# A change to a kernel

A Trainium2 kernel in Tile for eight cores. Each change is traced through the code before it is run; then its result is given, and at the end why.

## The inputs

From the reference program:

~~~python
D_MODEL = 1024
BATCH = 1
SEQ = 512
DEPTH = 1
NORM_EPS = 1e-6
D_FF = 2816
ATTN_HEAD_DIM = 64
ATTN_HEADS_PER_GROUP = 4
ATTN_GROUPS = ((128, 1), (512, 4), (2048, 16))
N_ATTN_GROUPS = 3
ATTN_WIDTH = N_ATTN_GROUPS * ATTN_HEADS_PER_GROUP * ATTN_HEAD_DIM
ATTN_OUT_WIDTH = ATTN_HEADS_PER_GROUP * ATTN_HEAD_DIM
ROPE_THETA = 500000.0
ROPE_DIM = ATTN_HEAD_DIM // 4
RWKV_HEAD_DIM = 64
RWKV_WIDTH = D_MODEL
RWKV_HEADS = RWKV_WIDTH // RWKV_HEAD_DIM
DECAY_LORA = 64
ICLR_LORA = 64
GATE_LORA = 160
RWKV_GN_EPS = 64e-5
RWKV_STREAM = 3 * RWKV_WIDTH + DECAY_LORA + ICLR_LORA + GATE_LORA
IN_COLS = 3 * ATTN_WIDTH + RWKV_STREAM + 2 * D_MODEL
kernel_name = 'hybrid_dilated_attn_rwkv7_macaron'
_drawn_inputs = setup_float32
def setup_float32(seed: int = 0) -> dict:
    key = jax.random.key(0)
    ks = iter(jax.random.split(key, 40))
    f32 = jnp.float32
    def nrm(shape, scale):
        return jax.random.normal(next(ks), shape, f32) * scale
    def gain(shape):
        return 1.0 + 0.05 * jax.random.normal(next(ks), shape, f32)
    L, D, F = DEPTH, D_MODEL, D_FF
    RW, H, N = RWKV_WIDTH, RWKV_HEADS, RWKV_HEAD_DIM
    return {
        'x': nrm((BATCH, SEQ, D), 1.0),
        'ffn1_norm': gain((L, D)),
        'ffn1_w_gate': nrm((L, D, F), D ** -0.5),
        'ffn1_w_up': nrm((L, D, F), D ** -0.5),
        'ffn1_w_down': nrm((L, F, D), F ** -0.5),
        'mix_norm': gain((L, D)),
        'w_in': nrm((L, D, IN_COLS), D ** -0.5),
        'gate_bias': nrm((L, 2 * D), 0.1),
        'attn_w_up': nrm((L, ATTN_OUT_WIDTH, D), ATTN_OUT_WIDTH ** -0.5),
        'rwkv_mu': jax.random.uniform(next(ks), (L, RWKV_STREAM), f32),
        'rwkv_w0': jax.random.uniform(next(ks), (L, RW), f32, -6.0, -1.0),
        'rwkv_w2': nrm((L, DECAY_LORA, RW), 0.1 * DECAY_LORA ** -0.5),
        'rwkv_a0': nrm((L, RW), 0.1),
        'rwkv_a2': nrm((L, ICLR_LORA, RW), 0.1 * ICLR_LORA ** -0.5),
        'rwkv_g2': nrm((L, GATE_LORA, RW), GATE_LORA ** -0.5),
        'rwkv_k_k': 0.85 + 0.05 * jax.random.normal(next(ks), (L, RW), f32),
        'rwkv_k_a': gain((L, RW)),
        'rwkv_r_k': nrm((L, H, N), 0.1),
        'rwkv_ln_w': gain((L, RW)),
        'rwkv_ln_b': nrm((L, RW), 0.02),
        'rwkv_w_out': nrm((L, RW, D), RW ** -0.5),
        'w_o': nrm((L, D, D), D ** -0.5),
        'ffn2_norm': gain((L, D)),
        'ffn2_w_gate': nrm((L, D, F), D ** -0.5),
        'ffn2_w_up': nrm((L, D, F), D ** -0.5),
        'ffn2_w_down': nrm((L, F, D), F ** -0.5),
        'final_norm': gain((D,)),
    }
def setup_float32(seed=0):
    import zlib
    import numpy as np
    out = dict(_drawn_inputs(seed))
    spreads = {}
    factors = {'gate_bias': 4.987,
     'rwkv_w2': 8.0,
     'rwkv_a0': 4.375,
     'rwkv_a2': 4.751,
     'rwkv_k_k': 4.424,
     'rwkv_k_a': 3.643,
     'rwkv_ln_w': 4.351,
     'rwkv_ln_b': 8.0,
     'ffn2_norm': 2.961}
    for name, (base, spread) in spreads.items():
        noise = np.random.default_rng([zlib.crc32(name.encode()), seed]).standard_normal(out[name].shape)
        drawn = base * np.exp(spread * noise) if base else spread * noise
        out[name] = jnp.asarray(drawn.astype(out[name].dtype))
    for name, factor in factors.items():
        out[name] = (out[name] * factor).astype(out[name].dtype)
    return out
def setup_inputs():
    return {k: jnp.asarray(v).astype(jnp.bfloat16) for k, v in setup_float32(0).items()}
~~~

## The kernel

This version passes the check below. Parts that the changes do not touch are left out, as marked.

~~~python
import numpy as np
import concourse.bass as bass
from concourse import mybir
FP = mybir.dt.float32
BF = mybir.dt.bfloat16
AF = mybir.ActivationFunctionType
OP = mybir.AluOpType
ALL = ("core_a", "core_b", "hbm")
GROUPS = [list(range(8))]
DBG_NAMES = []
DBG = False
S, D, F = 512, 1024, 2816
# ... lines 13 to 15 left out
EXPM05 = float(np.exp(-0.5))
# ... lines 17 to 33 left out
def _constants():
# ... lines 35 to 67 left out
    inv = 500000.0 ** (-np.arange(half) * (2.0 / 16))
    def rope(pos):
        ang = pos[None, :].astype(np.float64) * inv[:, None]
        c = np.ones((64, len(pos)))
        s = np.zeros((64, len(pos)))
        c[0:8] = c[8:16] = np.cos(ang)
        s[0:8] = s[8:16] = np.sin(ang)
        return np.concatenate([c, c], 0), np.concatenate([s, s], 0)
# ... lines 76 to 80 left out
    for h in range(2):
# ... lines 82 to 84 left out
        for r in (2 * h, 2 * h + 1):
# ... lines 86 to 91 left out
            ms.append(np.where(np.concatenate([m0, m1, m2], 1), 0.0, -1e30))
        percore.append(np.concatenate([c, s] + ms, 1))
    return _bf16(main), offs, _bf16(np.stack(percore))
def kernel(tc, ins, outs):
    nc = tc.nc
    V, A, T, G, SP = nc.vector, nc.scalar, nc.tensor, nc.gpsimd, nc.sync
# ... lines 98 to 103 left out
    LNEXP = "natural_log_exp_and_others"
    def dbg(name, ap):
        if DBG:
            t = nc.dram_tensor("dbg_" + name, list(ap.shape), ap.dtype)
            DBG_NAMES.append("dbg_" + name)
            SP.dma_start(out=t[tuple(slice(None) for _ in ap.shape)], in_=ap)
    ET = mybir.EngineType
    def after(inst, *others, sync=False):
        cls = mybir.DependencyClass.Sync if sync else mybir.DependencyClass.NoSync
        for o in others:
            tc.add_manual_dep(inst.ins, o.ins.name, mybir.DependencyInfo(cls, mybir.DependencyReason.SCHED_ONLY), reason="order")
        return inst
    from contextlib import ExitStack
    with ExitStack() as es:
        sb = es.enter_context(tc.sbuf_pool(name="sb", bufs=1))
        wk = es.enter_context(tc.sbuf_pool(name="wk", bufs=2))
        ps = es.enter_context(tc.psum_pool(name="ps", bufs=1))
        pcur = [sb]
        def st(shape, dt, name, tag=None, pool=None):
            return (pool or pcur[0]).tile(shape, dt, name=name, tag=tag or name)
        def scope(name):
            return tc.sbuf_pool(name=name, bufs=1, reuse_waits="tile")
        def pj(shape=(128, 512), dt=FP):
            return ps.tile(list(shape), dt, name="pj", tag="pj", bufs=3)
        def pkk(shape=(128, 512), dt=FP):
            return ps.tile(list(shape), dt, name="pkk", tag="pkk", bufs=1)
        def ph(H, shape=(128, 512), dt=FP):
            return ps.tile(list(shape), dt, name=f"ph{H}", tag=f"ph{H}", bufs=2)
        pid = SP.partition_id()
        pidg = G.partition_id()
# ... lines 134 to 139 stand in the diff
        xn = st([128, 4, 1024], BF, "xn", pool=p1p)
        idb = st([128, 256], BF, "idb")
        A.dma_start(out=idb[:], in_=cid_d[:, :])
        ident = idb[:, 0:128]
        blk = idb[:, 128:256]
        grow = st([8, 128], BF, "grow", pool=p1p)
        A.dma_start(out=grow[:], in_=ins["ffn1_norm"][0].rearrange("(a b) -> a b", a=8))
# ... lines 147 to 152 left out
        SP.dma_start(out=xo[:], in_=xf.rearrange("(n p) d -> p n d", p=128)[:, :, bass.ds(pid * 128, 128)])
        vrow = st([32, 128], BF, "vrow")
        vidx = {}
        G.memset(vrow[:], 0.0)
        def vload(names, ap, n=128):
            i = len(vidx)
            for q, nm in enumerate(names):
                vidx[nm] = i + q
            G.dma_start(out=vrow[i:i + len(names), 0:n], in_=ap)
        for nm in ("mix_norm", "rwkv_w0", "rwkv_a0", "rwkv_k_k", "rwkv_k_a", "rwkv_ln_w", "rwkv_ln_b", "ffn2_norm"):
# ... lines 163 to 165 left out
        vload(["mu_r", "mu_k", "mu_v"], mu3[:, bass.ds(pidg * 128, 128)])
        vload(["gbA", "gbR"], ins["gate_bias"][0].rearrange("(a b) -> a b", a=2)[:, bass.ds(pidg * 128, 128)])
        vload(["mu_l0", "mu_l1"], ins["rwkv_mu"][0, 3072:3328].rearrange("(a b) -> a b", a=2))
        vload(["mu_l2"], ins["rwkv_mu"][0:1, 3328:3360], 32)
        def load_down(name, src, pool, deps=None):
            w = st([128, 3, 8, 128], BF, name, pool=pool)
            v = src.rearrange("(r f) d -> f r d", r=8)
            for i, (o, n) in enumerate(PIECES):
# ... lines 174 to 183 left out
        w_lora = st([128, 8, 288], BF, "w_lora")
        SP.dma_start(out=w_lora[:], in_=win[:, :, C_L:C_L + 288])
        w_rkv = st([128, 3, 8, 128], BF, "w_rkv")
        SP.dma_start(out=w_rkv[:, 0], in_=win[:, :, bass.ds(pid * 128 + C_K, 128)])
        def mm(out, lhsT, rhs, start=True, stop=True):
            return T.matmul(out, lhsT=lhsT, rhs=rhs, start=start, stop=stop)
        eps = st([128, 4], FP, "eps")
        for i, e in enumerate((EPS, GN_EPS, 4 * EPS, 10.0 * float(np.log(2.0)))):
            V.memset(eps[:, i:i + 1], e)
        def rsqrt(out, in_, ei, scale=1.0):
# ... lines 194 to 196 left out
        def coll(bufs, sems):
            return tc.collective(replica_groups=GROUPS, shared_outs=bufs, sems=sems)
        def send(cc, sem, out, in_, pat=PAT):
            inc = cc.remote_dma_broadcast_einops(out, in_, remote_sem=sem, repeat=pat)
            cc.wait_inc(sem, inc, acquire=[out])
# ... lines 202 to 232 left out
        def ffn_hidden(cc, sems, halls, h, wgu, rsb, tag, first, mid=None):
            sit = iter(sems)
# ... lines 235 to 265 left out
        def send_ss(cc, sem, x, ssall, n=512):
            sq = wk.tile([128, 512], BF, name="sq", tag="sq")
# ... lines 268 to 274 left out
            send(cc, sem, ssall, sso[:, 0:n], "R p f -> S (R p) f")
            return last
        def token_rs(ssall, out, n=512):
            pb = ph(0)
            mm(pb[:, 0:n], ones16[:], ssall[:, 0:n])
            t = wk.tile([128, 512], FP, name="lnrs", tag="f32", bufs=2)
            a = A.activation(t[:, 0:n], pb[:, 0:n], AF.Ln, bias=eps[:, 0:1])
            return pb, (a, A.activation(out, t[:, 0:n], AF.Exp, scale=-0.5))
        xall = st([128, 8, 512], BF, "xall")
        ssall = st([8, 512], BF, "ssall")
# ... lines 285 to 288 left out
        vd = st([128, 8], FP, "vd")
        def vc(name, n=128):
            i = vidx[name]
            return vec[0:n, i:i + 1]
        with coll([h[:] for h in halls] + [xall[:], ssall[:]], 7) as cc:
            silu1 = ffn_hidden(cc, cc.sems, halls, h1, wgu1, rsb1, "a", True, mid=token_scales)
            for i, c0 in ((1, C_R), (2, C_V)):
                after(SP.dma_start(out=w_rkv[:, i], in_=win[:, :, bass.ds(pid * 128 + c0, 128)]), ffn_hidden.last, sync=True)
            xoT = st([128, 512], BF, "xoT", pool=p1p)
            tp = ph(1, [128, 4, 128], BF)
# ... lines 299 to 301 left out
            vps = ph(1, [128, 32], BF)
            T.transpose(vps[:], vrow[:], ident[0:32, 0:32])
            V.tensor_copy(vec[:], vps[:])
            for i, nm in enumerate(("rwkv_w0", "rwkv_a0", "rwkv_k_a")):
                V.tensor_scalar(vd[:, i:i + 1], vc(nm), 0.5, None, OP.mult)
            V.tensor_scalar(vd[:, 3:4], vc("rwkv_k_a"), -0.5, 1.0, OP.mult, OP.add)
            V.tensor_scalar(vd[:, 4:5], vc("gbA"), 0.5, None, OP.mult)
            V.tensor_scalar(vd[:, 5:6], vc("gbR"), 0.5, None, OP.mult)
            V.tensor_scalar(vd[:, 6:7], vc("mix_norm"), 0.5, None, OP.mult)
            V.tensor_scalar(vd[:, 7:8], vc("ffn2_norm"), 0.5, None, OP.mult)
            xog = st([128, 512], FP, "xog", pool=p1p)
            V.tensor_scalar(xog[:], xoT[:], vc("mix_norm"), None, OP.mult)
            om = st([128, 8], FP, "om", pool=sb)
            for i, nm in enumerate(("mu_r", "mu_v", "mu_l1", "mu_l2", "mu_l0", "mu_k")):
                V.tensor_scalar(om[:, i:i + 1], vc(nm), -1.0, 1.0, OP.mult, OP.add)
            pds = [ph(0, [128, 256]) for _ in range(2)]
# ... lines 318 to 323 left out
            tl1 = after(A.preload_act_table_set(LNEXP), silu1)
            for H in range(2):
                hs = slice(H * 256, (H + 1) * 256)
                f = [lambda: V.scalar_tensor_tensor(xg[:, hs], pds[H][:], vd[:, 6:7], xog[:, hs], OP.mult, OP.add),
                     lambda: V.scalar_tensor_tensor(x1[:, hs], pds[H][:], 0.5, xoT[:, hs], OP.mult, OP.add)]
                for g_ in f if H == 0 else f[::-1]:
                    g_()
                send(cc, cc.sems[4 + H], xall[:, :, hs], xg[:, hs])
            dbg("x1", x1[:])
            ssi = send_ss(cc, cc.sems[6], x1, ssall[:])
        def late(out, in_):
            after(SP.dma_start(out=out, in_=in_), ssi, sync=True)
# ... lines 336 to 342 stand in the diff
                late(w_at[:, :, sl, :], win[:, :, bass.ds(j_sp * 64 + part * 768 + g * 256, 64)])
        slots = list(enumerate(((1, 0), (2, 0), (0, 1), (0, 2), (1, 1), (1, 2), (2, 1), (2, 2), (0, 0))))
        load_at(slots[:2])
        late(cm[:], cmain_d[:, :])
        load_at(slots[2:])
        w_g = st([128, 2, 8, 128], BF, "w_g")
        for i in range(2):
            late(w_g[:, i], win[:, :, bass.ds(pid * 128 + C_G + i * 1024, 128)])
# ... lines 351 to 353 left out
        cpc = st([128, pc_np.shape[2]], BF, "cpc")
        late(cpc[:], cpc_d[bass.ds(half_sp, 1), :, :].rearrange("a p f -> (a p) f"))
# ... lines 356 to 362 left out
        late(gfin[:], ins["final_norm"][:].unsqueeze(0).broadcast_to([128, 128]))
        wgu2 = st([128, 8, 2 * FC], BF, "wgu2")
        late(wgu2[:, :, 0:FC], ins["ffn2_w_gate"][0].rearrange("(k p) f -> p k f", p=128))
        late(wgu2[:, :, FC:2 * FC], ins["ffn2_w_up"][0].rearrange("(k p) f -> p k f", p=128))
        wd2 = load_down("wd2", ins["ffn2_w_down"][0], sb, [ssi])
# ... lines 368 to 380 stand in the diff
        def proj(wfn, n=128, rhs=None, out=None, src=None):
            p = pj() if out is None else out
            for k in range(8):
                mm(p[0:n, :] if out is None else p, wfn(k), src[:, k, :] if rhs is None else rhs(k), k == 0, k == 7)
            return p
        def shift_post(ab, name):
            V.tensor_tensor(ab, ab, rsbh[:].unsqueeze(1).broadcast_to([128, 2, 512]), OP.mult)
            o = st([128, 512], BF, name)
            V.tensor_copy(o[:, 0:1], ab[:, 0, 0:1])
            V.tensor_tensor(o[:, 1:512], ab[:, 0, 1:512], ab[:, 1, 0:511], OP.add)
            return o
        def shift_norm(p, mu, omc, n, name):
            t1 = wk.tile([128, 512], BF, name="t1", tag="d", bufs=2)
            A.activation(t1[0:n, :], p[0:n, :], AF.Copy, scale=omc)
            o = st([128, 512], BF, name)
            V.tensor_copy(o[0:n, 0:1], t1[0:n, 0:1])
            V.scalar_tensor_tensor(o[0:n, 1:512], p[0:n, 0:511], mu, t1[0:n, 1:512], OP.mult, OP.add)
            return o
        c3 = lambda ap: ap.rearrange("p (m i) -> p m i", i=64)
        rmask = st([128, 8, 64], BF, "rmask")
        G.memset(rmask[:], 1.0)
        G.memset(rmask[:, :, 0:1], 0.0)
# ... lines 403 to 409 stand in the diff
        G.tensor_scalar(blkr[:], blk, vc("r_k"), None, OP.mult)
        tha = st([128, 512], BF, "tha")
        cs = st([128, 512], FP, "cs")
        kn = st([128, 512], BF, "kn")
        e2 = st([128, 512], BF, "e2")
        pc = st([128, 8], FP, "pc")
        at = st([128, 512], BF, "at")
        bt = st([128, 512], BF, "bt")
        kf = st([128, 512], BF, "kf")
        rt = st([128, 512], BF, "rt")
        kt = st([128, 512], BF, "kt")
        def raw(p, wfn, H):
            for k in range(8):
                r = mm(p[:, H * 256:(H + 1) * 256], wfn(k), xall[:, k, H * 256:(H + 1) * 256], k == 0, k == 7)
            return r
        def pre(i, part, p, H, col, eng):
            hs = slice(0, 512) if H is None else slice(H * 256, (H + 1) * 256)
            if eng is A:
                A.activation(abs_[i][:, part, hs], p[:, hs], AF.Copy, scale=col)
            else:
                V.tensor_scalar(abs_[i][:, part, hs], p[:, hs], col, None, OP.mult)
# ... lines 431 to 526 stand in the diff
            return ap.rearrange("p n h i -> p (n h) i")
        big, bigK, nat, ATs, cur, aoff, az, Wt = [{} for _ in range(8)]
        def tk(H, n, c):
            o = H * 256 + n * 128 + c * 64
# ... lines 531 to 533 left out
        def stage_A(H):
            B = st([128, 2, 2, 2, 64], BF, f"big{H}")
            ATc = st([128, 2, 2, 64], BF, f"ATc{H}")
            T0 = st([128, 2, 2, 2, 64], BF, f"T0{H}")
            ps_ = [ph(H, [128, 2, 2, 64]) for _ in range(2)]
            for h in range(2):
                for n in range(2):
                    for c in range(2):
                        t = tk(H, n, c)
                        mm(ps_[h][HS[c], n, 0, :], at[HS[h], t], bt[HS[h], t])
                        mm(ps_[h][HS[c], n, 1, :], bt[HS[h], t], at[HS[h], t])
            return lambda: mask_A(H, B, ATc, T0, ps_)
        def mask_A(H, B, ATc, T0, ps_):
# ... lines 547 to 550 left out
            V.tensor_tensor(f4(T0[:, 1]), f4(ATc[:]), b4("eye64"), OP.add)
            ATs[H] = ATc
            cur[H] = T0
        def stage_off(H, s):
            aoff[H, s] = st([128, 2, 2, 64], BF, f"aoff{H}{s}")
            G.tensor_tensor(f4(aoff[H, s][:]), big[H][:, :, :, 1, :].rearrange("p n h i -> p (n h) i"), b4(f"mk{s}"), OP.mult)
        def item_K(H, h):
# ... lines 558 to 560 left out
            for n in range(2):
                for c in range(2):
                    t = tk(H, n, c)
                    mm(p[HS[c], n, 0, :], kt[HS[h], t], at[HS[h], t])
                    mm(p[HS[c], n, 1, :], kt[HS[h], t], rt[HS[h], t])
                    mm(p[HS[c], n, 2, :], bt[HS[h], t], rt[HS[h], t])
            V.tensor_tensor(bigK[H][:, :, h].rearrange("p n a i -> p n (a i)"), p[:].rearrange("p n a i -> p n (a i)"), b4c("mkr", 0, 192), OP.mult)
        def item_N(H):
            N_ = st([128, 4, 2, 128], BF, f"nat{H}")
            p = pkk([128, 4, 2, 128], BF)
            for q, src in enumerate((bt, kt, vz, at)):
# ... lines 572 to 625 left out
        def stage_M(H):
            W, N_ = Wt[H], nat[H]
            for c in range(2):
# ... lines 629 to 634 left out
                V.tensor_tensor(par(MT, H, c), p[:, 0], b4("eye64", 2), OP.add)
                pcv = pc[:].rearrange("p (H n c) -> p H n c", H=2, c=2)[:, H, :, c]
                V.tensor_tensor(par(Np, H, c), p[:, 1], pcv.unsqueeze(2).broadcast_to([128, 2, 64]), OP.mult)
        def stage_G(H, c):
            W, N_ = Wt[H], nat[H]
            p = pkk([128, 2, 2, 64])
            for n in range(2):
                for h in range(2):
                    mm(p[HS[h], 0, n, :], W[HS[c], 0, n, h, :], bigK[H][HS[c], n, h, 2, :])
                    mm(p[HS[h], 1, n, :], W[HS[c], 1, n, h, :], bigK[H][HS[c], n, h, 2, :], True, False)
                    mm(p[HS[h], 1, n, :], N_[HS[c], 2, n, HS[h]], bigK[H][HS[c], n, h, 1, :], False, True)
            V.tensor_tensor(par(GT, H, c), p[:, 0], rt[:].rearrange("p (H n c i) -> p H n c i", H=2, c=2, i=64)[:, H, :, c, :], OP.add)
            A.copy(par(Y12, H, c), p[:, 1])
        def state(m):
            if m == 0:
                V.tensor_copy(Sst[:, 1, :], Np[:, 0, :])
                return
            p = ph(m // 4, [128, 64])
            for h in range(2):
                mm(p[HS[h], :], MT[HS[h], m, :], Sst[HS[h], m, :])
            V.scalar_tensor_tensor(Sst[:, m + 1, :], p[:], pc[:, m:m + 1], Np[:, m, :], OP.mult, OP.add)
        orw = st([128, 512], BF, "orw")
        fillers = []
        def stage_Y(H):
            hs = HB[H]
            Yb = st([128, 4, 64], BF, f"Yb{H}")
            p = ph(H, [128, 4, 64])
            for q in range(4):
                m = H * 4 + q
                if m:
                    for h in range(2):
                        mm(p[HS[h], q, :], Sst[HS[h], m, :], GT[HS[h], m, :])
            q0 = 1 if H == 0 else 0
            V.tensor_tensor(Yb[:, q0:4], p[:, q0:4], Y12[:, H * 4 + q0:H * 4 + 4], OP.add)
            if H == 0:
                V.tensor_copy(Yb[:, 0], Y12[:, 0])
            yield
            pce = ph(H, [128, 256])
            mm(pce[:], K("cen"), Yb[:].rearrange("p m i -> p (m i)"))
            ysq = wk.tile([128, 256], BF, name="ysq", tag="ysq")
            A.activation(ysq[:], pce[:], AF.Square)
            yield
            pvv = ph(H, [128, 256])
            mm(pvv[:], K("blkm"), ysq[:])
            rst = wk.tile([128, 256], FP, name="rst", tag="rst")
# ... lines 680 to 694 stand in the diff
        qk = st([128, 2, 256], BF, "qk")
        v12 = st([128, 256], BF, "v12")
        q0 = st([64, 256], BF, "q0")
        qkr = st([128, 512], BF, "qkr")
        q0r = st([64, 256], BF, "q0r")
# ... lines 700 to 734 stand in the diff
            p = pj()
            mm(p[0:n, 0:N], K("perm")[0:n, 0:n], x)
            t = wk.tile([128, 512], BF, name="rp", tag="rp")
            V.tensor_tensor(v(t[0:n, 0:N]), v(p[0:n, 0:N]), sin, OP.mult)
# ... lines 739 to 771 stand in the diff
            nm = [wk.tile([128, 8], FP, name="nm", tag="nm") for _ in range(2)]
            for rr in range(2):
                qs = slice(rr * 128, (rr + 1) * 128)
                s1r = s1[:, rr * 256:(rr + 1) * 256]
                mm(s1r, ident, amask(rr)[:, 512:768], True, False)
                for g in range(2):
                    mm(s1r[:, g * 128:(g + 1) * 128], qz[:, g, qs], qkr[:, 256 + rr * 128:256 + (rr + 1) * 128], False, g == 1)
                mm(s0[rr][:], ident, amask(rr)[:, 0:512], True, False)
                mm(s0[rr][:], q0r[:, qs], k0r[:], False, True)
                V.reduce_max(nm[rr][:, 1:2], s1r, axis=mybir.AxisListType.X)
                yield
                V.reduce_max(nm[rr][:, 0:1], s0[rr][:], axis=mybir.AxisListType.X)
                yield
            prs = []
            for rr in range(2):
                n_ = nm[rr]
                pr = wk.tile([128, 768], BF, name="pr", tag="pr")
                prs.append(pr)
                V.tensor_tensor(n_[:, 2:3], n_[:, 0:1], n_[:, 1:2], OP.max)
                V.tensor_scalar(n_[:, 2:3], n_[:, 2:3], -0.125, None, OP.mult)
                for q, (s_, o, w) in enumerate(((s0[rr][:], 0, 512), (s1[:, rr * 256:(rr + 1) * 256], 512, 256))):
                    A.activation(pr[:, o:o + w], s_, AF.Exp, scale=0.125, bias=n_[:, 2:3], accum_out=n_[:, 3 + q:4 + q])
                yield
            pps, prTs = [], []
            for rr in range(2):
                n_ = nm[rr]
                V.tensor_tensor(n_[:, 5:6], n_[:, 3:4], n_[:, 4:5], OP.add)
                V.reciprocal(n_[:, 6:7], n_[:, 5:6])
                V.tensor_scalar(prs[rr][:], prs[rr][:], n_[:, 6:7], None, OP.mult)
                yield
                pp = pj([128, 6, 128], BF)
                for t in range(6):
                    T.transpose(pp[:, t, :], prs[rr][:, t * 128:(t + 1) * 128], ident)
                prT = wk.tile([128, 6, 128], BF, name="prT", tag="prT")
                A.copy(prT[:], pp[:])
                prTs.append(prT)
            yield
            for rr in range(2):
                qs = slice(rr * 128, (rr + 1) * 128)
                pat = pj([64, 128])
                for t in range(6):
                    lv = v0n[:, t, :] if t < 4 else v12n[:, rr, (t - 4) * 64:(t - 3) * 64]
                    mm(pat[:], lv, prTs[rr][:, t, :], t == 0, t == 5)
                V.tensor_copy(ato[:, qs], pat[:])
                yield
            while "cc" not in done:
# ... lines 818 to 838 stand in the diff
            mm(pg2[:], g2[0:32, 1, :], zls[1][0:32, :], False, True)
            A.copy(gg[:], pg2[:])
            yield
# ... lines 842 to 847 stand in the diff
        def fill(us, q=True):
            if q:
                next(sz_, None)
                next(sq_, None)
            credit[0] += us
            while credit[0] > 0:
                c = next(sp_, None)
                if c is None:
# ... lines 856 to 877 stand in the diff
        none = lambda: None
        jobs = iter([job_rk, lambda: item_K(0, 0), lambda: item_K(0, 1), lambda: item_K(1, 0), lambda: item_K(1, 1),
                     none, lambda: item_N(0), lambda: item_N(1), lambda: item_Z(0), lambda: item_Z(1)])
        for q, sr in enumerate(SS):
# ... lines 882 to 949 stand in the diff
        for hh in range(2):
            for jj in range(4):
                mm(pya[:, hh * 256:(hh + 1) * 256], w_up[:, jj, :], atall[:, 2 * jj + hh, :], jj == 0, jj == 3)
        mA = st([128, 512], BF, "mA")
        V.scalar_tensor_tensor(
            mA[:].rearrange("p (l q) -> p q l", q=4), gates[0][:].rearrange("p (l q) -> p q l", q=4), 1.0,
            pya[:].rearrange("p (q l) -> p q l", q=4), OP.add, OP.mult)
        mg = st([128, 512], BF, "mg")
        for H in range(2):
            hs = slice(H * 256, (H + 1) * 256)
            pyr = ph(H, [128, 256])
            for k in range(8):
                mm(pyr[:], w_out[:, k, :], oall[:, k, hs], k == 0, k == 7)
            mR = wk.tile([128, 256], BF, name="mR", tag="mR")
            V.scalar_tensor_tensor(mR[:], gates[1][:, hs], 1.0, pyr[:], OP.add, OP.mult)
            V.tensor_tensor(mg[:, hs], mA[:, hs], mR[:], OP.add)
            send(cc, sems[3 + H], mall[:, :, hs], mg[:, hs])
        A.preload_act_table_set(LNEXP)
        pxs = []
        for H in range(2):
            px = ph(H, [128, 256])
            for k in range(8):
                mm(px[:], w_o[:, k, :], mall[:, k, HB[H]], k == 0, k == 7)
            pxs.append(px)
        for H in range(2):
            hs = HB[H]
            V.scalar_tensor_tensor(x2g[:, hs], pxs[H][:], vd[:, 7:8], x1h[:, hs], OP.mult, OP.add)
            send(cc, sems[5 + H], x2all[:, :, hs], x2g[:, hs])
            V.scalar_tensor_tensor(x2[:, hs], pxs[H][:], 0.5, x1[:, hs], OP.mult, OP.add)
            send_ss(cc, sems[7 + H], x2[:, hs], ss2all[H][:], 256)
        dbg("x2", x2[:])
        A.copy(x2b[:], x2[:])
        cc2.__exit__(None, None, None)
        pmx.__exit__(None, None, None)
        p2 = scope("p2")
        pcur[0] = p2p = p2.__enter__()
        halls = [st([128, 8, 512], BF, f"hallb{i}") for i in range(3)]
        fall = st([128, 8, 4, 129], BF, "fall")
        cc3 = coll([h[:] for h in halls] + [fall[:]], 7)
        cc = cc3.__enter__()
        sems = list(cc.sems)
        rs_i = iter(range(2))
        def token_scales2():
            H = next(rs_i)
            token_rs(ss2all[H], rsb2[:, H * 256:(H + 1) * 256], 256)
            if H == 1:
                A.preload_act_table_set("silu_and_others")
        if True:
            hid2 = ffn_hidden(cc, sems, halls, x2all, wgu2, rsb2, "b", False, mid=token_scales2)
# ... lines 999 to 1010 left out
        for t in range(4):
# ... lines 1012 to 1017 left out
            if t % 2:
                send(cc, sems[5 + t // 2], fall[:, :, t - 1:t + 1, :], fin[:, t - 1:t + 1, :], "R p t f -> S p R t f")
# ... lines 1020 to 1031 left out
~~~

## The check

Each version is built for the chip and then run in the instruction-level simulator with its race detector on. The run must end, and the outputs must be finite and agree with the reference within bounds. A version can fail by a data race, a semaphore race, a deadlock, NaN or inf, wrong values, a read of memory that it has not written, or a refusal by the build. The simulator fills memory that was never written with NaN and refuses most reads of bytes that still belong to an earlier tile. Tile gives a tile its slot at its first write; tiles of one tag take their slots in the order in which the code first writes them, while other ready work may be reordered; a deadlock over slots is found when the kernel is built. The race detector takes semaphore waits and drains, with what follows from them, as order. Queue order serves between TensorE's matmuls and transposes, except in the row-tile case below; on another engine it does not order a compute instruction's write after an earlier compute instruction's read, whatever the distance. It also counts as data races, when nothing orders them, two engines on one PSUM bank and 32-partition quadrant, reads included; two matmuls from different row tiles of one tiling mode into one bank and quadrant; and two Pool instructions in which different Q7 cores both read or both write the same 16 partitions, the cores being counted from each operand's start partition. A wait on an engine's compute instruction covers its earlier compute instructions. Most reads of SBUF or PSUM bytes last written under another tensor's name are refused, padding included.

## Change 1, to the kernel above

~~~diff
--- before.py
+++ after.py
@@ -134,6 +134,7 @@
         half_sp = SP.snap(pid % 2)
         j_sp = SP.snap(pid // 2)
         half_t = T.snap(T.partition_id() % 2)
+        half_g = G.snap(pidg % 2)
         p1 = scope("p1")
         p1p = p1.__enter__()
         xf = ins["x"].rearrange("b s d -> (b s) d")
@@ -336,7 +337,6 @@
         w2 = st([128, 128], BF, "w2")
         late(w2[0:64, :], ins["rwkv_w2"][0])
         late(w2[64:128, :], ins["rwkv_a2"][0])
-        w_g = st([128, 2, 8, 128], BF, "w_g")
         w_at = st([128, 8, 9, 64], BF, "w_at")
         def load_at(sls):
             for sl, (part, g) in sls:
@@ -368,13 +368,13 @@
         x2 = st([128, 512], FP, "x2")
         x2b = st([128, 512], BF, "x2b")
         x2g = st([128, 512], BF, "x2g")
-        x2all = st([128, 8, 512], BF, "x2all")
+        x2all = xall
+        mall = st([128, 8, 512], BF, "mall")
         ss2all = [st([8, 256], BF, f"ss2all{q}") for q in range(2)]
         rsb2 = st([128, 512], FP, "rsb2")
         p1.__exit__(None, None, None)
         pmx = scope("pmx")
         pcur[0] = pmx.__enter__()
-        mall = xall
         atall = st([64, 8, 256], BF, "atall")
         oall = st([128, 8, 512], BF, "oall")
         rsbh = st([128, 512], BF, "rsbh")
@@ -403,7 +403,6 @@
         e1 = st([128, 8, 65], BF, "e1")
         G.memset(e1[:, :, 0:1], 1.0)
         abs_ = [oall[:, 2 * i:2 * i + 2, :] for i in range(4)]
-        xh = x2all
         qz = st([128, 2, 256], BF, "qz")
         G.memset(qz[:], 0.0)
         blkr = st([128, 128], BF, "blkr")
@@ -431,96 +430,107 @@
         WL, WK, WR, WV = (lambda k: w_lora[:, k, 0:128]), (lambda k: w_rkv[:, 0, k, :]), (lambda k: w_rkv[:, 1, k, :]), (lambda k: w_rkv[:, 2, k, :])
         ml, mk_, mr, mv = vc("mu_l0"), vc("mu_k"), vc("mu_r"), vc("mu_v")
         ol, ok_, or_, ov = om[:, 4:5], om[:, 5:6], om[:, 0:1], om[:, 1:2]
-        def xnorm(e, k):
-            e.tensor_tensor(xh[:, k, :], xall[:, k, :], rsbh[:], OP.mult)
         mae = tc.manual_schedule(engines={ET.Activation, ET.DVE, ET.Pool})
         mae.__enter__()
         HB = (slice(0, 256), slice(256, 512))
-        p_l, p_k = pj(), pj()
-        raw(p_l, WL, 0)
-        pre(0, 0, p_l, 0, ol, A)
-        pre(0, 1, p_l, 0, ml, A)
-        raw(p_k, WK, 0)
-        pre(1, 0, p_k, 0, ok_, A)
-        pre(1, 1, p_k, 0, mk_, V)
-        pb, _ = token_rs(ssall, rsbh[:])
-        raw(p_l, WL, 1)
-        pre(0, 0, p_l, 1, ol, V)
-        pre(0, 1, p_l, 1, ml, V)
-        A.preload_act_table_set("exp_and_others")
-        zl0 = shift_post(abs_[0], "zl0")
-        for k in (2, 3, 4, 5, 6, 7):
-            xnorm(G, k)
-        raw(p_k, WK, 1)
-        pre(1, 0, p_k, 1, ok_, A)
-        pre(1, 1, p_k, 1, mk_, V)
-        A.activation(zl0[0:64, :], zl0[0:64, :], AF.Tanh)
-        p_r = pj()
-        raw(p_r, WR, 0)
-        raw(p_r, WR, 1)
-        pre(2, 0, p_r, None, or_, A)
-        kz = shift_post(abs_[1], "kz")
-        pu_ = ph(0)
-        mm(pu_[:], w2[0:64, :], zl0[0:64, :])
-        thw = wk.tile([128, 512], FP, name="thw", tag="f32", bufs=2)
-        A.activation(thw[:], pu_[:], AF.Tanh, scale=0.5, bias=vd[:, 0:1])
-        pa_ = ph(1)
-        mm(pa_[:], w2[64:128, :], zl0[64:128, :])
-        A.activation(tha[:], pa_[:], AF.Tanh, scale=0.5, bias=vd[:, 1:2])
-        A.preload_act_table_set(LNEXP)
-        pre(2, 1, p_r, None, mr, A)
         rz = st([128, 512], BF, "rz")
         vz = st([128, 512], BF, "vz")
+        cosp, sinp = cpc[:, 0:256], cpc[:, 256:512]
+        rsq = st([128, 256], BF, "rsq")
+        cosr = st([128, 256], BF, "cosr")
+        sinr = st([128, 256], BF, "sinr")
+        def zs(p, z, H):
+            hs = HB[H]
+            V.tensor_tensor(z[:, hs], p[:, hs], rsbh[:, hs], OP.mult)
+        def mix(z, o, omc, mu, H):
+            a = wk.tile([128, 256], BF, name="mxa", tag="mxa")
+            hs = HB[H]
+            V.tensor_scalar(a[:], z[:, hs], omc, None, OP.mult)
+            if H == 0:
+                V.tensor_copy(o[:, 0:1], a[:, 0:1])
+                V.scalar_tensor_tensor(o[:, 1:256], z[:, 0:255], mu, a[:, 1:256], OP.mult, OP.add)
+            else:
+                V.scalar_tensor_tensor(o[:, hs], z[:, 255:511], mu, a[:], OP.mult, OP.add)
         def r_mult(i, H, e):
             ab = abs_[i][:, :, HB[H]]
             e.tensor_tensor(ab, ab, rsbh[:, HB[H]].unsqueeze(1).broadcast_to([128, 2, 256]), OP.mult)
         def r_add(i, o, e):
             e.tensor_copy(o[:, 0:1], abs_[i][:, 0, 0:1])
             e.tensor_tensor(o[:, 1:512], abs_[i][:, 0, 1:512], abs_[i][:, 1, 0:511], OP.add)
+        zl0 = st([128, 512], BF, "zl0")
+        kz = st([128, 512], BF, "kz")
+        zr = [wk.tile([128, 512], BF, name="zr", tag="zr") for _ in range(2)]
+        p_l, p_k, p_r = pj(), pj(), pj()
+        raw(p_l, WL, 0)
+        raw(p_k, WK, 0)
+        token_rs(ssall, rsbh[:])
+        A.preload_act_table_set("exp_and_others")
+        raw(p_l, WL, 1)
+        zs(p_l, zr[0], 0)
+        mix(zr[0], zl0, ol, ml, 0)
+        raw(p_k, WK, 1)
+        zs(p_l, zr[0], 1)
+        mix(zr[0], zl0, ol, ml, 1)
+        A.activation(zl0[0:64, :], zl0[0:64, :], AF.Tanh)
+        raw(p_r, WR, 0)
+        pu_ = ph(0)
+        mm(pu_[:], w2[0:64, :], zl0[0:64, :])
+        pa_ = ph(1)
+        mm(pa_[:], w2[64:128, :], zl0[64:128, :])
+        thw = wk.tile([128, 512], FP, name="thw", tag="f32", bufs=2)
+        A.activation(thw[:], pu_[:], AF.Tanh, scale=0.5, bias=vd[:, 0:1])
+        A.activation(tha[:], pa_[:], AF.Tanh, scale=0.5, bias=vd[:, 1:2])
+        A.preload_act_table_set(LNEXP)
+        rsv = rsbh[:].rearrange("p (l r) -> p l r", r=4)[:, :, bass.ds(half_g * 2, 2)].rearrange("p l r -> p r l")
+        G.tensor_copy(rsq[:].rearrange("p (r l) -> p r l", r=2), rsv)
+        G.tensor_tensor(cosr[:], cosp, rsq[:], OP.mult)
+        G.tensor_tensor(sinr[:], sinp, rsq[:], OP.mult)
         for H in range(2):
-            r_mult(2, H, G)
-        r_add(2, rz, G)
+            zs(p_k, zr[1], H)
+            mix(zr[1], kz, ok_, mk_, H)
+        raw(p_r, WR, 1)
         kk = wk.tile([128, 512], BF, name="kk", tag="kk", bufs=1)
+        ksq = wk.tile([128, 512], BF, name="ksq", tag="sq")
         V.tensor_scalar(kk[:], kz[:], vc("rwkv_k_k"), None, OP.mult)
-        ksq = wk.tile([128, 512], BF, name="ksq", tag="sq")
         V.tensor_tensor(ksq[:], kk[:], kk[:], OP.mult)
+        lw = wk.tile([128, 512], FP, name="lw", tag="f32", bufs=2)
+        V.tensor_scalar(lw[:], thw[:], 1.0, -0.5 * EXPM05, OP.add, OP.mult)
+        rm = rmask[:].rearrange("p a b -> p (a b)")
+        def scan(H):
+            V.tensor_tensor_scan(cs[:, HB[H]], rm[:, HB[H]], lw[:, HB[H]], 0.0, OP.mult, OP.add)
         p_v = pj()
         raw(p_v, WV, 0)
         pk = ph(0)
         mm(pk[:], blk, ksq[:])
         raw(p_v, WV, 1)
-        lw = wk.tile([128, 512], FP, name="lw", tag="f32", bufs=2)
-        V.tensor_scalar(lw[:], thw[:], 1.0, -0.5 * EXPM05, OP.add, OP.mult)
-        rm = rmask[:].rearrange("p a b -> p (a b)")
-        def scan(H):
-            V.tensor_tensor_scan(cs[:, HB[H]], rm[:, HB[H]], lw[:, HB[H]], 0.0, OP.mult, OP.add)
+        pre(2, 0, p_r, None, or_, A)
+        pre(2, 1, p_r, None, mr, A)
+        for H in range(2):
+            r_mult(2, H, G)
+        r_add(2, rz, G)
+        inv = wk.tile([128, 512], FP, name="inv", tag="inv", bufs=1)
+        invh = wk.tile([128, 512], BF, name="invh", tag="d", bufs=2)
+        nak = wk.tile([128, 512], BF, name="nak", tag="d", bufs=2)
         scan(0)
-        inv = wk.tile([128, 512], FP, name="inv", tag="inv", bufs=1)
         V.tensor_scalar(inv[:], pk[:], 1e-24, None, OP.max)
-        scan(1)
-        A.activation(inv[:], inv[:], AF.Ln, scale=float(2.0 ** 20))
-        invh = wk.tile([128, 512], BF, name="invh", tag="d", bufs=2)
-        A.activation(invh[:], inv[:], AF.Exp, scale=-0.5, bias=eps[:, 3:4])
-        nak = wk.tile([128, 512], BF, name="nak", tag="d", bufs=2)
+        for H in range(2):
+            A.activation(inv[:, HB[H]], inv[:, HB[H]], AF.Ln, scale=float(2.0 ** 20))
+            A.activation(invh[:, HB[H]], inv[:, HB[H]], AF.Exp, scale=-0.5, bias=eps[:, 3:4])
+            A.activation(e1[:, 4 * H:4 * H + 4, 1:65], c3(cs[:, HB[H]]), AF.Exp)
+            A.activation(e2[:, HB[H]], cs[:, HB[H]], AF.Exp, scale=-1.0)
+            if H == 0:
+                scan(1)
+        A.activation(pc[:], c3(cs[:])[:, :, 63], AF.Exp)
         V.tensor_scalar(nak[:], tha[:], -0.5, -0.5, OP.mult, OP.add)
         V.tensor_scalar(kf[:], tha[:], vd[:, 2:3], vd[:, 3:4], OP.mult, OP.add)
-        V.tensor_tensor(kf[:], kf[:], kz[:], OP.mult)
-        xnorm(V, 0)
-        V.tensor_tensor(kn[:], kk[:], invh[:], OP.mult)
-        xnorm(V, 1)
-        V.tensor_tensor(nak[:], nak[:], kn[:], OP.mult)
         for H in range(2):
-            A.activation(e1[:, 4 * H:4 * H + 4, 1:65], c3(cs[:, HB[H]]), AF.Exp)
-            A.activation(e2[:, HB[H]], cs[:, HB[H]], AF.Exp, scale=-1.0)
-        A.activation(pc[:], c3(cs[:])[:, :, 63], AF.Exp)
+            hs = HB[H]
+            V.tensor_tensor(kn[:, hs], kk[:, hs], invh[:, hs], OP.mult)
+            V.tensor_tensor(nak[:, hs], nak[:, hs], kn[:, hs], OP.mult)
+            V.tensor_tensor(c3(at[:, hs]), c3(kn[:, hs]), e1[:, 4 * H:4 * H + 4, 0:64], OP.mult)
+            V.tensor_tensor(bt[:, hs], nak[:, hs], e2[:, hs], OP.mult)
         pre(3, 0, p_v, None, ov, A)
         pre(3, 1, p_v, None, mv, A)
-        A.preload_act_table_set("exp_and_others")
-        def decayed(H):
-            V.tensor_tensor(c3(at[:, HB[H]]), c3(kn[:, HB[H]]), e1[:, 4 * H:4 * H + 4, 0:64], OP.mult)
-            V.tensor_tensor(bt[:, HB[H]], nak[:, HB[H]], e2[:, HB[H]], OP.mult)
-        decayed(0)
-        decayed(1)
         def b4(name, n=4, w=64):
             return K(name).unsqueeze(1).broadcast_to([128, n, w])
         def f4(ap):
@@ -680,15 +690,15 @@
             rsqrt(rst[:], pvv[:], 1)
             yield
             yn = wk.tile([128, 256], BF, name="yn", tag="yn")
-            V.tensor_tensor(yn[:], pce[:], rst[:], OP.mult)
-            V.scalar_tensor_tensor(yn[:], yn[:], vc("rwkv_ln_w"), bon[:, hs], OP.mult, OP.add)
-            V.scalar_tensor_tensor(orw[:, hs], yn[:], vc("rwkv_ln_b"), gg[:, hs], OP.add, OP.mult)
+            V.scalar_tensor_tensor(yn[:], pce[:], vc("rwkv_ln_w"), rst[:], OP.mult, OP.mult)
+            V.tensor_tensor(yn[:], yn[:], bon[:, hs], OP.add)
+            V.tensor_tensor(orw[:, hs], yn[:], gg[:, hs], OP.mult)
             send(cc, sems[H], oall[:, :, hs], orw[:, hs])
         bon = st([128, 512], BF, "bon")
         gg = st([128, 512], BF, "gg")
         ato = st([64, 256], BF, "ato")
         def projg(out, wfn, rhs):
-            for q, k in enumerate((2, 3, 4, 5, 6, 7, 0, 1)):
+            for q, k in enumerate(range(8)):
                 mm(out, wfn(k), rhs(k), q == 0, q == 7)
                 yield out.shape[-1] * 0.00052
         kv0 = st([128, 512], BF, "kv0")
@@ -700,35 +710,42 @@
         k0r = st([64, 512], BF, "k0r")
         v0n = st([128, 4, 64], BF, "v0n")
         v12n = st([128, 2, 128], BF, "v12n")
-        cosp, sinp = cpc[:, 0:256], cpc[:, 256:512]
         amask = lambda rr: cpc[:, 512 + rr * 768:512 + (rr + 1) * 768]
-        xv = xh[:].rearrange("p k (l r) -> p k l r", r=4)
+        xv = xall[:].rearrange("p k (l r) -> p k l r", r=4)
         done = set()
         zls = {}
         def stream_p():
-            xhr = lambda k: xh[:, k, :]
+            xhr = lambda k: xall[:, k, :]
             xqr = lambda k: xv[:, k, :, bass.ds(half_t * 2, 2)].rearrange("p l r -> p r l")
             wsl = lambda a, b: (lambda k: w_at[:, k, a:b, :].rearrange("p a b -> p (a b)"))
+            for i, (n, nm_, c0) in enumerate(((128, "mu_l1", 128), (32, "mu_l2", 256))):
+                pz = pj()
+                yield from projg(pz[0:n, :], lambda k: w_lora[:, k, c0:c0 + n], xhr)
+                zn = wk.tile([128, 512], BF, name="zn", tag="zr")
+                V.tensor_tensor(zn[0:n, :], pz[0:n, :], rsbh[0:n, :], OP.mult)
+                t1 = wk.tile([128, 512], BF, name="t1", tag="d", bufs=2)
+                A.activation(t1[0:n, :], zn[0:n, :], AF.Copy, scale=om[0:n, 2 + i:3 + i])
+                yield 0.0
+                o = st([128, 512], BF, f"zl{i + 1}")
+                V.tensor_copy(o[0:n, 0:1], t1[0:n, 0:1])
+                V.scalar_tensor_tensor(o[0:n, 1:512], zn[0:n, 0:511], vc(nm_, n), t1[0:n, 1:512], OP.mult, OP.add)
+                zls[i] = o
+            done.add("zl")
             pkv = pj()
             yield from projg(pkv[:], wsl(0, 2), xhr)
-            A.copy(kv0[:], pkv[:])
+            V.tensor_tensor(kv0[:], pkv[:], rsbh[:], OP.mult)
+            done.add("kv0")
             pqk = pj()
             yield from projg(pqk[:, 0:256], wsl(2, 4), xqr)
             yield from projg(pqk[:, 256:512], wsl(4, 6), xqr)
             A.copy(qk[:].rearrange("p a b -> p (a b)"), pqk[:])
+            done.add("qk")
             pqv = pj()
             yield from projg(pqv[:, 0:256], wsl(6, 8), xqr)
             yield from projg(pqv[0:64, 256:512], wsl(8, 9), xqr)
-            A.copy(v12[:], pqv[:, 0:256])
-            A.copy(q0[:], pqv[0:64, 256:512])
+            V.tensor_tensor(v12[:], pqv[:, 0:256], rsq[:], OP.mult)
+            V.tensor_copy(q0[:], pqv[0:64, 256:512])
             done.add("qkv")
-            for i, (n, nm_, c0) in enumerate(((128, "mu_l1", 128), (32, "mu_l2", 256))):
-                pz = pj()
-                if i:
-                    done.add("zl2")
-                yield from projg(pz[0:n, :], lambda k: w_lora[:, k, c0:c0 + n], xhr)
-                zls[i] = shift_norm(pz, vc(nm_, n), om[0:n, 2 + i:3 + i], n, f"zl{i + 1}")
-            done.add("zl")
         def rope(x, xo_, n, N, cos, sin, two):
             v = (lambda ap: ap.rearrange("p (a b) -> p a b", a=2)) if two else (lambda ap: ap)
             G.tensor_tensor(v(xo_), v(x), cos, OP.mult)
@@ -739,33 +756,40 @@
             yield
             V.tensor_tensor(xo_, xo_, t[0:n, 0:N], OP.add)
         def stream_q():
-            while "qkv" not in done:
-                yield
-            yield
             two = lambda ap: ap.unsqueeze(1).broadcast_to([128, 2, 256])
-            r1 = rope(qk[:].rearrange("p a b -> p (a b)"), qkr[:], 128, 512, two(cosp), two(sinp), True)
-            r2 = rope(q0[:], q0r[:], 64, 256, cosp[0:64], sinp[0:64], False)
+            r1 = rope(qk[:].rearrange("p a b -> p (a b)"), qkr[:], 128, 512, two(cosr[:]), two(sinr[:]), True)
+            r2 = rope(q0[:], q0r[:], 64, 256, cosr[0:64], sinr[0:64], False)
             r3 = rope(kv0[0:64, :], k0r[:], 64, 512, K("cosn")[0:64], K("sinn")[0:64], False)
-            next(r1)
-            yield
-            next(r2)
+            while "kv0" not in done:
+                yield
+            yield
+            next(r3)
+            yield
             pv = pj([128, 4, 64], BF)
             for t in range(4):
                 T.transpose(pv[:, t, :], kv0[64:128, t * 128:(t + 1) * 128], ident[64:128, 64:128])
             A.copy(v0n[:], pv[:])
+            next(r3, None)
+            while "qk" not in done:
+                yield
+            yield
+            next(r1)
+            yield
             next(r1, None)
             for g in range(2):
                 G.tensor_copy(qz[HS[g], g, :], qkr[HS[g], 0:256])
-            yield
-            next(r3)
+            while "qkv" not in done:
+                yield
+            yield
+            next(r2)
+            yield
             pv = pj([128, 2, 128], BF)
             for t in range(2):
                 T.transpose(pv[:, t, :], v12[:, t * 128:(t + 1) * 128], ident)
             A.copy(v12n[:], pv[:])
             next(r2, None)
             yield
-            next(r3, None)
-            while "zl2" not in done:
+            while "gn" not in done:
                 yield
             s1 = pj()
             s0 = [pj(), pkk()]
@@ -818,21 +842,24 @@
                 yield
             send(cc, sems[2], atall[:], ato[:])
             done.add("att")
-        A_tables = []
         def stream_z():
             while "zl" not in done:
                 yield
             yield
+            ez = [wk.tile([128, 512], FP, name="ez", tag="f32", bufs=2) for _ in range(2)]
             for i, n in enumerate((128, 32)):
                 z = zls[i]
-                A.activation(z[0:n, :], z[0:n, :], AF.Tanh, scale=0.5)
-            A_tables.append(1)
+                A.activation(ez[i][0:n, :], z[0:n, :], AF.Exp, scale=-1.0)
+            while "rz" not in done:
+                yield
             rk = wk.tile([128, 512], BF, name="rk", tag="rk", bufs=1)
             G.tensor_tensor(rk[:], rz[:], kf[:], OP.mult)
             yield
             for i, n in enumerate((128, 32)):
                 z = zls[i]
-                V.tensor_scalar(z[0:n, :], z[0:n, :], 0.5, 0.5, OP.mult, OP.add)
+                V.tensor_scalar(ez[i][0:n, :], ez[i][0:n, :], 1.0, None, OP.add)
+                with nc.allow_low_precision(reason="sigmoid in bf16, no sums"):
+                    V.reciprocal(z[0:n, :], ez[i][0:n, :])
             yield
             pg2 = pj()
             mm(pg2[:], g2[:, 0, :], zls[0][:], True, False)
@@ -842,6 +869,7 @@
             pbn = pj()
             mm(pbn[:], blkr[:], rk[:])
             V.tensor_tensor(bon[:], pbn[:], vz[:], OP.mult)
+            V.tensor_scalar(bon[:], bon[:], vc("rwkv_ln_b"), None, OP.add)
             done.add("z")
         sp_, sq_, sz_ = stream_p(), stream_q(), stream_z()
         credit = [0.0]
@@ -856,22 +884,24 @@
                     credit[0] = 0.0
                     break
                 credit[0] -= c
-        fill(1.6)
-        mA0, mA1 = stage_A(0), stage_A(1)
+        mA0 = stage_A(0)
+        fill(0.3)
+        mA1 = stage_A(1)
         mA0()
         stage_off(0, 4)
+        V.tensor_tensor(kf[:], kf[:], kz[:], OP.mult)
         SS = (1, 4, 8, 16, 32)
-        fill(0.6)
+        fill(0.3)
         X0 = round_X(0, 1)
         mA1()
+        stage_off(1, 4)
         r_mult(3, 0, G)
-        stage_off(1, 4)
         r_mult(3, 1, G)
         stage_off(0, 8)
         r_add(3, vz, G)
         for H, s_ in ((1, 8), (0, 16), (1, 16), (0, 32), (1, 32)):
             stage_off(H, s_)
-        fill(0.5)
+        done.add("rz")
         def job_rk():
             V.tensor_tensor(c3(rt[:]), c3(rz[:]), e1[:, :, 1:65], OP.mult)
             V.tensor_tensor(kt[:], kf[:], e2[:], OP.mult)
@@ -882,68 +912,71 @@
             round_T(0, sr, X0)
             X1 = round_X(1, sr)
             next(jobs)()
-            fill(0.5)
+            fill(0.45)
             if q < 4:
                 X0 = round_X(0, SS[q + 1])
             else:
                 stage_W(0)
             round_T(1, sr, X1)
             next(jobs)()
-            fill(0.5)
+            fill(0.45)
+        cc2 = coll([oall[:], mall[:], atall[:], x2all[:], ss2all[0][:], ss2all[1][:]], 9)
+        cc = cc2.__enter__()
+        sems = list(cc.sems)
+        done.add("cc")
         stage_M(0)
         state(0)
-        fill(0.2)
+        fill(0.3)
         state(1)
         stage_W(1)
         fill(0.3)
         state(2)
         stage_M(1)
-        fill(0.2)
+        fill(0.3)
+        stage_G(0, 0)
         state(3)
-        stage_G(0, 0)
-        fill(0.2)
+        fill(0.3)
+        stage_G(0, 1)
         state(4)
-        stage_G(0, 1)
-        fill(0.2)
-        state(5)
-        stage_G(1, 0)
-        fill(0.3)
-        state(6)
-        stage_G(1, 1)
         y0 = stage_Y(0)
         next(y0)
         fill(0.3)
-        y1 = stage_Y(1)
-        next(y1)
+        stage_G(1, 0)
+        state(5)
         next(y0)
         fill(0.3)
+        stage_G(1, 1)
+        state(6)
+        next(y0)
+        fill(0.2)
+        y1 = stage_Y(1)
         next(y1)
         while "z" not in done:
             fill(0.4)
-        cc2 = coll([oall[:], mall[:], atall[:], x2all[:], ss2all[0][:], ss2all[1][:]], 9)
-        cc = cc2.__enter__()
-        sems = list(cc.sems)
-        done.add("cc")
-        A.preload_act_table_set(LNEXP)
-        next(y0)
+        next(y0, None)
+        fill(0.2)
         next(y1)
-        next(y0, None)
+        fill(0.2)
+        next(y1)
         next(y1, None)
+        done.add("gn")
+        while "qkv" not in done:
+            fill(0.5)
         gates = []
         for i in range(2):
             pgt = ph(i)
             for k in range(8):
-                mm(pgt[:], w_g[:, i, k, :], xh[:, k, :], k == 0, k == 7)
+                mm(pgt[:], w_g[:, i, k, :], xall[:, k, :], k == 0, k == 7)
                 if k % 4 == 3:
                     next(sq_, None)
-            gates.append(pgt)
+            gt = st([128, 512], BF, f"gate{i}")
+            V.tensor_tensor(gt[:], pgt[:], rsbh[:], OP.mult)
+            gates.append(gt)
         while "att" not in done:
-            next(sq_, None)
+            fill(0.5)
         A.preload_act_table_set("exp_and_others")
         for i in range(2):
-            gt = st([128, 512], BF, f"gate{i}")
-            A.activation(gt[:], gates[i][:], AF.Tanh, scale=0.5, bias=vd[:, 4 + i:5 + i])
-            gates[i] = gt
+            A.activation(gates[i][:], gates[i][:], AF.Tanh, scale=0.5, bias=vd[:, 4 + i:5 + i])
         x1h = st([128, 512], FP, "x1h")
         V.tensor_scalar(x1h[:], x1[:], vc("ffn2_norm"), None, OP.mult)
         pya = pj()
~~~

### Trace

1. Hunks in order.
 - `half_g`: a Pool register.
 - One `w_g` tile call is removed.
 - `x2all = xall`; `mall` becomes an sb tile of 8 KiB per partition; `xh` goes.
 - The front end now has `zs`/`mix`, tags `zr` and `mxa`, tiles `rsq`, `cosr`, `sinr`.
 - `stage_Y`: the affine is rearranged.
 - `stream_p` reads `xall` and scales outputs by `rsbh` or `rsq`, with zl first.
 - `stream_q` order changes, with new flags `kv0`, `qk`, `gn`.
 - `stream_z`: Exp plus reciprocal replaces Tanh; `ln_b` goes into `bon`.
 - The schedule: `cc2` opens before `stage_M(0)`, and gates are scaled on the Vector engine.

2. `w_g`: the removed call was never written. A second `w_g = st(...)` stands in unchanged lines before `late(w_g[:, i], ...)`, so gates read a written tile. In sb, `mall` replaces the old `x2all`, both [128, 8, 512] BF. New growth is `rsq`, `cosr`, `sinr` at 512 B each, `zr` 2 x 1024, `mxa` 2 x 512: 4608 B. The total cannot be formed from the printed lines.

3. Is `mix` the old token shift? Old: o[t] = omc·p[t]·rs[t] + mu·p[t-1]·rs[t-1]. New: z = p·rs. Half 0 writes column 0 from `a[:, 0:1]` and columns 1..255 from `z[:, 0:255]` and `a[:, 1:256]`. Half 1 writes 256..511 from `z[:, 255:511]` and `a`. Column 255 of z was written by `zs(..., 0)`. Both agree. The om columns are right: `mu_l0` 4, `mu_k` 5.

4. PSUM in the front end. `p_l, p_k, p_r` take three `pj` slots; `p_v` needs one back. The last reader of `p_l` is `zs(p_l, zr[0], 1)`, which needs `raw(p_l, WL, 1)` and the `rsbh` of `token_rs`, both issued earlier. No cycle. Does `raw(p_l, WL, 1)` with start clear half 0? It clears bits, not data, and half 0 is already complete; the Trainium skill's PSUM page says only the bits go. Bank sharing between TensorE and the Vector reader is ordered by Tile.

5. Tags. `f32`, two slots: lnrs, thw, lw, ez0, ez1. lw waits for lnrs, read by the Exp of `token_rs`; ez0 waits for thw (last read by lw's op); ez1 for lw (last read by `scan(1)`). All those reads are earlier. `d`: invh, nak, then t1 twice; invh is freed by kn and nak by bt, both before the first `fill`. `zr`: `zr[0]`, `zr[1]`, zn, zn, first written in that order. `mxa` rotates two slots, readers just after writers.

6. Activation order: `token_rs` uses Ln/Exp, a preload of exp_and_others precedes the three Tanhs, then LNEXP stays for the Ln/Exp loop, `stream_z` Exp, `rsqrt` and attention Exp. Before the gate Tanhs exp_and_others is loaded. In the half loop, the A order for H=0 needs `scan(0)` and `inv`, both issued; H=1 needs `scan(1)`, issued between. The Vector order does not wait on H=1's A work before `scan(1)`. No cycle.

7. Is `rsq` in the query's column order? `xqr` takes (l r), r in half·2..+2, as r l; `rsv` does the same with `half_g`, giving [128, 2, 128] on both sides. Both halves come from partition id mod 2. All operands are SBUF, so Pool can reach them. q, k of groups 1, 2: the raw `qk` is roped with `cosr`/`sinr`, one factor rs per column, and the perm matmul moves partitions only, so linearity gives rs·rope. `kv0` is scaled by `rsbh` and uses plain `cosn`; `v12` is scaled by `rsq`. `q0` is raw and uses `cosr[0:64]`. Each is scaled exactly once. Gates: `pgt·rsbh` then tanh, once.

8. Flags. `stream_p` yields 0.0 after a scale; `c is None` is false, so the fill continues. zl, kv0, qk, qkv are each added after their writes are emitted. `stream_q` cannot pass `while "qkv"` until `stream_p` has allocated its last tile, so attention's two long-held `pj` tiles never meet an open projection. pg2 and pbn are emitted before `gn`, since "z" precedes it. With one open projection, two slots remain for rope, transposes and z, each finished with earlier-issued readers. No deadlock over slots appears.

9. `stream_z`: 1/(1+exp(-z)) equals the old 0.5·tanh(z/2)+0.5. ez rows 0:n are written before they are read; rows 0:32 only for zl2. `rk` reads `kf` after "rz"; `kf *= kz` is emitted before "rz" and before `job_rk`. `z` is overwritten by a reciprocal that depends on ez, hence after A's read. `allow_low_precision` covers the bf16 output.

10. `stage_Y`: (pce·ln_w·rst + bon + ln_b)·gg, as before. Segments: y0 is advanced four times, y1 four. y0's first segment needs Sst 1..3 and GT of half 0: state(2) and both `stage_G(0, ·)` precede. y1 needs Sst 4..7: state(6) and `stage_G(1, 1)` precede. The last segments follow "z" and the opening of `cc2`. state(4) follows `stage_M(1)`. pce holds one `ph` slot of two, pvv takes the other, and y0's last segment comes before y1's pce on another tag.

11. Can a peer's x2 land in `xall` while it is still read here? Reads after `cc2` opens: the rest of `stream_p` and the gates. A peer sends `x2g` only after px, which reads this core's slice of `mall`. That slice is sent from `mg`, which needs both gates, `pya` and `pyr`. Both pgt groups read all of `xall`; zl1/zl2 feed gg, then orw and oall, then pyr; kv0, qk and pqv feed attention, then atall and pya. The early raw projections feed the same chain. So even reordered TensorE reads are ordered by data before the send.

12. Early `cc2` also exposes `oall`, whose planes hold `abs_`. The last uses, `r_add(2)` and `r_add(3)`, are emitted before the opening, and the planes of `abs_[0]`, `abs_[1]` are no longer touched. `mall` and `atall` are fresh tiles with no earlier reader. The collective's opening lines are not printed beyond `coll`.

13. Pool cores: new Pool work starts at partition 0. The `qz` copies at partition 64 follow the Vector add, which waited on Pool's rope, itself after the memset. No Vector op gained SBUF inputs in different quadrants.

14. No fault was found. The riskiest access is the late read of `xall` beside remote x2 writes; `send(cc, sems[3 + H], mall[:, :, hs], mg[:, hs])`, with `mg` depending on every such read, closes it. What stays open is the space sum and the unseen lines. The forecast is a pass.

Verdict before the run: it passes the check (chance of passing: 77 in 100).

### Result

The version passed the check.

## Why change 1 passed

A near version read memory that it had not written, or went out of bounds:

~~~text
concourse.bass_interp.WorkerFailure: Worker process crashed during simulation: 1 (exit code 1), 2 (exit code 1), 3 (exit code 1), 4 (exit code 1), 5 (exit code 1), 6 (exit code 1), 7 (exit code 1), 8 (exit code 1)
Worker 1 raised RuntimeError: Attempt to read data for sbuf tensor cs_526 (id: 79) accessed memory that's potentially conflicting with
- wgu1_121 (line 123, id: 9)
- xo_124 (line 123, id: 10)
~~~

From that version to this one:

~~~diff
--- before.py
+++ after.py
@@ -519,5 +519,6 @@
             A.activation(e1[:, 4 * H:4 * H + 4, 1:65], c3(cs[:, HB[H]]), AF.Exp)
             A.activation(e2[:, HB[H]], cs[:, HB[H]], AF.Exp, scale=-1.0)
-        scan(1)
+            if H == 0:
+                scan(1)
         A.activation(pc[:], c3(cs[:])[:, :, 63], AF.Exp)
         V.tensor_scalar(nak[:], tha[:], -0.5, -0.5, OP.mult, OP.add)
~~~

The near version broke in the half-wise Activation loop. For H = 1, `A.activation(e1[:, 4 * H:4 * H + 4, 1:65], c3(cs[:, HB[H]]), AF.Exp)` and the `e2` line after it read `cs[:, 256:512]`. Only `scan(1)` writes those columns. Here `if H == 0:` / `scan(1)` stands at the end of the first trip, so the write precedes the H = 1 reads in the code, and Tile's tracking makes those reads wait for it.

The near version differs only there: `scan(1)` followed the loop. Its H = 1 reads came before any write of that half, so there was no earlier write to wait for. Its message fits: a read of `cs_526` touched bytes "potentially conflicting with" `wgu1_121` and `xo_124`, earlier tiles' data. The message names no instruction; the `e1` read, first to touch that half, is the likely one.

The deciding rule is the check's: most reads of bytes still belonging to an earlier tile are refused, and this one was. `scan(0)` stands before the loop, covering H = 0, and the `pc` read follows both scans.

On a chip. No chip run of this version is shown, and a pass in the simulator leaves that open.

The trace in hindsight. Step 6 decided it: "H=1 needs `scan(1)`, issued between". That is the line in which the near version differs, though step 14 ranked the late reads of `xall` as riskier.

Recounted: the 4608 B growth (1536 + 2048 + 1024), the four advances each of y0 and y1, and the `f32` rotation all hold.

The pass settles the open space sum of step 2, since the kernel built. It also bears out, in the simulator, what steps 11 and 12 conclude about `xall` and `oall`. Step 12 rested on the opening of the collective; step 8 on stage code partly left out.

To carry over. When a loop over halves reads a tile that separate calls fill half by half, run each trip by hand and check that the call filling that half stands before its first read in the code, not after the loop.
